# A change to a kernel

A Trainium2 kernel in Tile. Each change is traced through the code before it is run; then its result is given, and at the end why.

## The inputs

From the reference program:

~~~python
D_MODEL = 1024
BATCH = 1
SEQ = 512
DEPTH = 1
DA_HEADS = 4
DA_HEAD_DIM = 64
DA_V_DIM = 2 * DA_HEAD_DIM
DA_QK_WIDTH = DA_HEADS * 2 * DA_HEAD_DIM
DA_WIDTH = DA_HEADS * DA_V_DIM
Q_BLOCK = 128
HB_HEADS = 4
HB_HEAD_DIM = 64
HB_WIDTH = HB_HEADS * HB_HEAD_DIM
MAX_NEG_LOGIT = 80.0
GC_HEADS = 4
GC_KEY_DIM = 32
GC_VAL_DIM = 64
GC_KEY_WIDTH = GC_HEADS * GC_KEY_DIM
GC_WIDTH = GC_HEADS * GC_VAL_DIM
GC_GATE_RANK = 16
GC_GATE_NORMALIZER = 16.0
CHUNK = 64
N_BRANCH = 3
D_FF = 4 * D_MODEL
N_MOD = 6
EPS = 1e-6
IN_SIZES = (DA_QK_WIDTH, DA_QK_WIDTH, DA_WIDTH,
            HB_WIDTH, HB_WIDTH, HB_WIDTH, HB_WIDTH, HB_WIDTH,
            GC_KEY_WIDTH, GC_KEY_WIDTH, GC_WIDTH, GC_WIDTH,
            GC_GATE_RANK, GC_GATE_RANK,
            N_BRANCH * D_MODEL)
D_IN = (2 * DA_QK_WIDTH + DA_WIDTH + 5 * HB_WIDTH + 2 * GC_KEY_WIDTH + 2 * GC_WIDTH
        + 2 * GC_GATE_RANK + N_BRANCH * D_MODEL)
kernel_name = "hybrid_diffattn_hgrn2_gla_encoder"
def setup_inputs(seed: int = 0) -> dict:
    key = jax.random.key(seed)
    ks = jax.random.split(key, 21)
    nrm = lambda k, shape, scale: jax.random.normal(k, shape, jnp.float32) * scale
    gain = lambda k, shape: 1.0 + 0.05 * jax.random.normal(k, shape, jnp.float32)
    return {
        "x": nrm(ks[0], (BATCH, SEQ, D_MODEL), 1.0),
        "c": nrm(ks[1], (BATCH, D_MODEL), 1.0),
        "ada_w": nrm(ks[2], (DEPTH, D_MODEL, N_MOD * D_MODEL), 0.5 * D_MODEL ** -0.5),
        "ada_b": nrm(ks[3], (DEPTH, N_MOD * D_MODEL), 0.02),
        "norm_mix_g": gain(ks[4], (DEPTH, D_MODEL)),
        "norm_mlp_g": gain(ks[5], (DEPTH, D_MODEL)),
        "w_in": nrm(ks[6], (DEPTH, D_MODEL, D_IN), D_MODEL ** -0.5),
        "diff_lambda": nrm(ks[7], (DEPTH, 4, DA_HEAD_DIM), 0.1),
        "diff_subln_g": gain(ks[8], (DEPTH, DA_V_DIM)),
        "hgrn_lb_logits": nrm(ks[9], (DEPTH, 2, HB_WIDTH), 0.1),
        "hgrn_norm_g": gain(ks[10], (DEPTH, HB_HEAD_DIM)),
        "gla_gate_w2": nrm(ks[11], (DEPTH, 2, GC_GATE_RANK, GC_KEY_WIDTH), GC_GATE_RANK ** -0.5),
        "gla_gate_b": nrm(ks[12], (DEPTH, 2, GC_KEY_WIDTH), 0.1),
        "gla_norm_g": gain(ks[13], (DEPTH, GC_VAL_DIM)),
        "w_up_a": nrm(ks[14], (DEPTH, DA_WIDTH, D_MODEL), DA_WIDTH ** -0.5),
        "w_up_b": nrm(ks[15], (DEPTH, HB_WIDTH, D_MODEL), HB_WIDTH ** -0.5),
        "w_up_c": nrm(ks[16], (DEPTH, GC_WIDTH, D_MODEL), GC_WIDTH ** -0.5),
        "w_out": nrm(ks[17], (DEPTH, D_MODEL, D_MODEL), D_MODEL ** -0.5),
        "mlp_w1": nrm(ks[18], (DEPTH, D_MODEL, D_FF), D_MODEL ** -0.5),
        "mlp_w2": nrm(ks[19], (DEPTH, D_FF, D_MODEL), D_FF ** -0.5),
        "final_norm_g": gain(ks[20], (D_MODEL,)),
    }
def setup_inputs(seed=0):
    import zlib
    import numpy as np
    out = dict(_drawn_inputs(seed))
    spreads = {}
    factors = {'norm_mix_g': 3.859,
     'diff_lambda': 4.482,
     'diff_subln_g': 43.869,
     'hgrn_norm_g': 8.0,
     'gla_gate_w2': 3.248,
     'gla_gate_b': 8.0,
     'gla_norm_g': 8.0,
     'norm_mlp_g': 8.0}
    for name, (base, spread) in spreads.items():
        noise = np.random.default_rng([zlib.crc32(name.encode()), seed]).standard_normal(out[name].shape)
        drawn = base * np.exp(spread * noise) if base else spread * noise
        out[name] = __import__('jax').numpy.asarray(drawn.astype(out[name].dtype))
    for name, factor in factors.items():
        out[name] = (out[name] * factor).astype(out[name].dtype)
    return out
~~~

## The kernel

This version passes the check below. Parts that the changes do not touch are left out, as marked.

~~~python
from collections import deque
from contextlib import ExitStack, nullcontext
import numpy as np
import concourse.bass as bass
import concourse.tile as tile
from concourse import mybir
from concourse.masks import make_identity
from concourse._compat import with_exitstack
F32 = mybir.dt.float32
F32R = mybir.dt.float32r
U8 = mybir.dt.uint8
AF = mybir.ActivationFunctionType
# ... lines 13 to 15 left out
P = 128
S = 512
D = 1024
KT = D // P
# ... lines 20 to 25 stand in the diff
AQ, AK, AV = 0, 512, 1024
BQ, BFF, BFB, BI, BG = 1536, 1792, 2048, 2304, 2560
# ... lines 28 to 36 left out
@with_exitstack
def tile_trunk(ctx, tc, xT, cols, lam_p, w2blk, ada, slab, wtok, wlr, wck, wcq, wg, watt, wgate, wup_bc, wup_a, wout,
# ... lines 39 to 57 stand in the diff
        return pm.tile([P, S], F32, tag="mm", name=name)
    def ps_lv(name):
        return pl.tile([P, S], F32, tag="lv", name=name)
    def ps_ms(name):
        return pt.tile([P, S], F32, tag="ms", name=name)
    A.preload_act_table_set("natural_log_exp_and_others")
    warm = st("warm", mybir.dt.bfloat16)
    V.memset(warm, 0.0)
# ... lines 66 to 94 stand in the diff
    V.tensor_tensor(cs, C("c", 0, 8), ct, ALU.mult)
    x_t = []
    for k in range(KT):
        t = st(f"x{k}", pool=xp)
        nc.sync.dma_start(t, xT[k])
        x_t.append(t)
    def ada_unit(u, pool=None):
        accs = [sm.tile([P, 256], F32, tag="acc", name=f"acc{u}{i}", bufs=6) for i in range(2)]
        for i in range(2):
            w = (pool or wp).tile([P, 4, 256], F32, tag="wr", name=f"ada{u}{i}", bufs=6 if pool else 4)
            nc.sync.dma_start(w, ada[u, :, 4 * i:4 * i + 4, :])
            for k in range(4):
                kk = 4 * i + k
                acc = accs[k % 2]
                if kk < 2:
                    V.tensor_scalar(acc, w[:, k, :], cs[:, kk:kk + 1], None, ALU.mult)
                else:
                    V.scalar_tensor_tensor(acc, w[:, k, :], cs[:, kk:kk + 1], acc, ALU.mult, ALU.add)
        ps = ps_ms(f"adp{u}")
        for i in range(2):
# ... lines 115 to 120 stand in the diff
        A.activation(L[:, sl], L[:, sl], AF.Exp, scale=-0.5)
        if newton:
            t = st(name + "n", pool=pool)
            V.tensor_tensor(t[:, sl], L[:, sl], L[:, sl], ALU.mult)
            V.scalar_tensor_tensor(t[:, sl], ms[:, sl], EPS, t[:, sl], ALU.add, ALU.mult)
            V.tensor_scalar(t[:, sl], t[:, sl], -0.5, 1.5, ALU.mult, ALU.add)
            V.tensor_tensor(L[:, sl], L[:, sl], t[:, sl], ALU.mult)
        return L
    def split(src, name, pool=None, sl=slice(0, S), hi=None, lo=None, tag="t"):
        if hi is None:
            hi = pool.tile([P, S], F32R, tag=tag, name=name + "h")
            lo = pool.tile([P, S], F32R, tag=tag, name=name + "l")
        A.copy(hi[:, sl], src)
        V.tensor_tensor(lo[:, sl], src, hi[:, sl].bitcast(F32), ALU.subtract)
        return hi, lo
# ... lines 136 to 139 left out
    def pump(n):
        while queue and n > 0:
# ... lines 142 to 144 left out
            except StopIteration:
                queue.popleft()
    def need(gen):
# ... lines 148 to 154 stand in the diff
            lo = (pool or wp).tile(shape, F32R, tag="wl", name=name + "l")
            A.copy(hi, raw)
            (eng or V).tensor_tensor(lo, raw, hi.bitcast(F32), ALU.subtract)
        return hi, lo
    def mm3(ps, wh, wl, xh, xl, first, last):
        T.matmul(ps, wh, xh, start=first, stop=False)
        T.matmul(ps, wh, xl, start=False, stop=False)
        T.matmul(ps, wl, xh, start=False, stop=last)
    def square_sum(ms, src, name, first, last, eng, sls):
# ... lines 164 to 170 stand in the diff
            T.matmul(m[:, sl], onesD, lo[:, sl], start=False, stop=last)
    msx = ps_ms("msx")
    for k in range(KT):
        square_sum([msx], x_t[k], f"sq{k}", k == 0, k == KT - 1, G if k % 3 == 1 else V, [slice(0, S)])
    rx = rstd_of(msx, "rx")
    modc = const.tile([P, 48], F32, name="modc")
# ... lines 177 to 183 stand in the diff
        def first(k):
            ps = ada_unit(k, ad0)
# ... lines 186 to 189 left out
            hf = st(f"hf{k}")
# ... lines 191 to 194 left out
        ws = [first(0)]
        for k in range(KT):
            if k + 1 < KT:
                ws.append(first(k + 1))
            wh, wl = ws[k]
            for u in range(6):
                mm3(slab_ps[u], wh[:, u * P:(u + 1) * P], wl[:, u * P:(u + 1) * P], *hT[k], k == 0, k == KT - 1)
    def proj(src, name):
        wh, wl = weights(src, name, [P, KT, P])
        ps = ps_mm(name + "p")
# ... lines 205 to 208 left out
    def proj_tok(u, evac):
        parts = [weights(wtok[u, :, i * 4:(i + 1) * 4, :], f"wt{u}{i}", [P, 4, 256]) for i in range(2)]
        for t2 in range(2):
            ps = ps_mm(f"tp{u}{t2}")
            for e in range(2):
                t = t2 * 2 + e
                o = ps[:, e * 256:(e + 1) * 256]
                for k in range(KT):
                    wh, wl = (w[:, k % 4, :] for w in parts[k // 4])
                    hh, hl = (h[:, t * P:(t + 1) * P] for h in hT[k])
# ... lines 219 to 224 left out
    def sig_of(ps, name, pool=None):
        m, u = st(name + "m", pool=pool), st(name + "u", pool=pool)
        V.tensor_scalar(m, ps, 40.0, None, ALU.min)
        A.activation(u, m, AF.Exp)
        A.activation(u, u, AF.Ln, bias=one1[:, 0:1])
        G.tensor_tensor(m, m, u, ALU.subtract)
        A.activation(m, m, AF.Exp)
# ... lines 232 to 252 stand in the diff
    A.activation(lamv[:, 0:2], lamv[:, 0:2], AF.Exp)
# ... lines 254 to 274 stand in the diff
    vlp = zs.enter_context(pool_of("vlp", 2))
# ... lines 276 to 282 stand in the diff
    def hg_prep(ps, j, d, pool):
        n = f"hg{j}{d}"
        m, t, la, y, k = (st(n + s, pool=pool) for s in "mtayk")
        lbc, lc1 = lb[:, 2 * d + j:2 * d + j + 1], lb[:, 4 + 2 * d + j:4 + 2 * d + j + 1]
        V.tensor_scalar(m, ps, -80.0, None, ALU.max)
        V.tensor_scalar(t, ps, 40.0, 0.0, ALU.add, ALU.min)
        A.activation(y, m, AF.Exp, scale=-1.0)
        V.tensor_scalar(m, m, -40.0, None, ALU.max)
        V.tensor_scalar(k, y, E40, None, ALU.min)
        A.activation(la, k, AF.Ln, bias=one1[:, 0:1])
        G.tensor_tensor(m, m, la, ALU.add)
        G.tensor_tensor(la, t, la, ALU.subtract)
        A.activation(k, m, AF.Exp, scale=-1.0)
# ... lines 296 to 309 left out
        A.activation(m, m, AF.Exp, scale=-1.0)
        A.activation(la, m, AF.Ln, bias=one1[:, 0:1])
# ... lines 312 to 314 left out
    def scan_tile(n, pool, q, kf, kb, laf, lab, rows, vi, pairs, f_v, npump, done):
        st = lambda name: pool.tile([P, S], F32, tag="t", name=name)
        nh = len(rows)
        step = P // nh
        Pf, X = st(n + "P"), st(n + "X")
# ... lines 320 to 330 left out
        for li, B in enumerate(LEVELS):
# ... lines 332 to 350 left out
        ks = st(n + "ks")
# ... lines 352 to 406 left out
    def level_scores(n, B, ea, eb, rows, step, SC, mask, npump):
        for h, r0 in enumerate(rows):
            ps = ps_lv(f"{n}l{B}h{h}")
            for c in range(4):
                cc = slice(c * P, (c + 1) * P)
# ... lines 412 to 417 left out
    def head_norm(o, n, blk, g, extra, pool, dst):
        sq = st(n + "sq", pool=pool)
        A.activation(sq, o, AF.Square)
        ms = ps_ms(n + "ms")
        T.matmul(ms, blk, sq, start=True, stop=True)
# ... lines 423 to 431 left out
    cp = [ys.enter_context(pool_of(f"cp{i}", 12, "right")) for i in range(2)]
    hg = []
    for j in range(2):
# ... lines 435 to 439 left out
        hg.append((q, kf, kb, laf, lab))
    sg = [None] * 4
# ... lines 442 to 454 stand in the diff
            z = ps_mm(f"glz{d}")
            T.matmul(z, w2b[:, d, :], lr[0:32, :], start=True, stop=True)
            gl[d] = gl_prep(z, d, glp)
            yield
# ... lines 459 to 470 stand in the diff
    glp = cp[0]
    obc = [None] * 4
# ... lines 473 to 483 left out
    def gdone(pr, o):
        need(f_cg[pr])
        obc[2 + pr] = head_norm(o, f"Gn{pr}", blk64, C("g_gl"), sg[2 + pr], cp[0], op)
# ... lines 487 to 493 stand in the diff
    f_av = [later(proj_tok(2 + half, av_evac(half))) for half in range(2)]
    qk = [None] * 4
    def att_proj(hd):
# ... lines 497 to 507 stand in the diff
    scan_tile("G", glp, gl["q"], gl["k"], gl["k"], gl[0], gl[1], (0, 32, 64, 96), 1, (0, 1), f_cv, 2, gdone)
    for g in f_av + f_att:
        need(g)
    zs.close()
# ... lines 512 to 554 left out
    def merge_bc(m):
        ps = yield from proj(wgate[KT + m], f"gb{m}")
        gb = gate_of(ps, f"gbs{m}")
        ps = yield from proj(wgate[2 * KT + m], f"gc{m}")
        gc = gate_of(ps, f"gcs{m}")
        wh, wl = weights(wup_bc[m], f"ubc{m}", [P, 4, P])
        for b, g in ((0, gb), (2, gc)):
            ps = ps_mm(f"up{m}{b}")
# ... lines 563 to 576 stand in the diff
            mod_cols(ps, i, ADA_BLK[2 * u + i])
    for hd in range(4):
# ... lines 579 to 591 left out
        ps = yield from proj(wgate[m], f"ga{m}")
        gas[m] = gate_of(ps, f"gas{m}")
    for m in range(KT):
# ... lines 595 to 597 left out
        wh, wl = weights(wup_a[m], f"ua{m}", [P, 4, P])
        ps = ps_mm(f"upa{m}")
# ... lines 600 to 603 left out
        mh, ml = st(f"mgh{m}", F32R, mp), st(f"mgl{m}", F32R, mp)
        A.mul(mh, part[m], 0.5)
        V.scalar_tensor_tensor(ml, part[m], 0.5, mh.bitcast(F32), ALU.mult, ALU.subtract)
        mg.append((mh, ml))
# ... lines 608 to 732 stand in the diff
    return np.stack([w[:, s:s + n].reshape(-1, P, n).transpose(1, 0, 2) for s in starts])
def layout(x, c, ada_w, ada_b, norm_mix_g, norm_mlp_g, w_in, diff_lambda, diff_subln_g, hgrn_lb_logits, hgrn_norm_g,
           gla_gate_w2, gla_gate_b, gla_norm_g, w_up_a, w_up_b, w_up_c, w_out, mlp_w1, mlp_w2, final_norm_g):
# ... lines 736 to 752 left out
    mcols = [P * m for m in range(KT)]
    s = np.arange(P)
    blk = lambda b: (s[:, None] // b) == (s[None, :] // b)
# ... lines 756 to 761 stand in the diff
        wtok=_units(w, [BI, CV, AV, AV + 256], 256), wlr=_units(w, [CLR])[0], wck=_units(w, [CK])[0],
        wcq=_units(w, [CQ])[0], wg=_units(w, [BG, BG + P, CG, CG + P]),
# ... lines 764 to 771 stand in the diff
    from concourse.bass_utils import run_bass_kernel_spmd
    arrays = {k: np.ascontiguousarray(v) for k, v in layout(**{k: np.asarray(v) for k, v in inputs.items()}).items()}
    nc = bacc.Bacc("TRN2", target_bir_lowering=False, num_devices=1)
# ... lines 775 to 781 stand in the diff
    return np.ascontiguousarray(o.reshape(D, S).T).reshape(1, S, D)
~~~

## The check

Each version is built for the chip and then run in the instruction-level simulator with its race detector on. The run must end, and the outputs must be finite and agree with the reference within bounds. A version can fail by a data race, a semaphore race, a deadlock, NaN or inf, wrong values, a read of memory that it has not written, or a refusal by the build. The simulator fills memory that was never written with NaN and refuses most reads of bytes that still belong to an earlier tile. Tile gives a tile its slot at its first write; tiles of one tag take their slots in the order in which the code first writes them, while other ready work may be reordered; a deadlock over slots is found when the kernel is built. The race detector takes semaphore waits and drains, with what follows from them, as order. Queue order serves between TensorE's matmuls and transposes, except in the row-tile case below; on another engine it does not order a compute instruction's write after an earlier compute instruction's read, whatever the distance. It also counts as data races, when nothing orders them, two engines on one PSUM bank and 32-partition quadrant, reads included; two matmuls from different row tiles of one tiling mode into one bank and quadrant; and two Pool instructions in which different Q7 cores both read or both write the same 16 partitions, the cores being counted from each operand's start partition. A wait on an engine's compute instruction covers its earlier compute instructions. Most reads of SBUF or PSUM bytes last written under another tensor's name are refused, padding included.

## Change 1, to the kernel above

~~~diff
--- before.py
+++ after.py
@@ -20,6 +20,8 @@
 FF = 4096
 EPS = 1e-6
 LEVELS = (64, 32, 16, 8, 4, 2, 1)
+LD_W = LD_E = None
+LD_WM = LD_C = LD_N = LD_H = 200
 E40 = float(np.float32(np.exp(40.0)))
 BIG = 1e38
 LAM_INIT = 0.8 - 0.6 * 1.0
@@ -39,19 +41,21 @@
                w1, w2, negdist, lmask, bmask, outT):
     nc = tc.nc
     V, A, G, T = nc.vector, nc.scalar, nc.gpsimd, nc.tensor
+    def pool_of(name, n, side="left"):
+        return tc.tile_pool(name=name, bufs=n, side=side, reuse_waits="tile")
     const = ctx.enter_context(tc.tile_pool(name="const", bufs=1))
-    hp = ctx.enter_context(tc.tile_pool(name="hp", bufs=16))
     wp = ctx.enter_context(tc.tile_pool(name="wp", bufs=3))
-    gp = ctx.enter_context(tc.tile_pool(name="gp", bufs=7))
     xp = ctx.enter_context(tc.tile_pool(name="xp", bufs=8))
-    op = ctx.enter_context(tc.tile_pool(name="op", bufs=8))
-    vp = ctx.enter_context(tc.tile_pool(name="vp", bufs=4))
-    sm = ctx.enter_context(tc.tile_pool(name="sm", bufs=4))
+    ms_ = ExitStack()
+    c2 = ms_.enter_context(pool_of("c2", 1))
+    hp = ms_.enter_context(pool_of("hp", 16))
+    gp = ms_.enter_context(pool_of("gp", 7))
+    op = ms_.enter_context(pool_of("op", 8))
+    vp = ms_.enter_context(pool_of("vp", 4))
+    sm = ms_.enter_context(pool_of("sm", 4))
     pm = ctx.enter_context(tc.tile_pool(name="pm", bufs=3, space=PSUM))
     pl = ctx.enter_context(tc.tile_pool(name="pl", bufs=3, space=PSUM))
     pt = ctx.enter_context(tc.tile_pool(name="pt", bufs=2, space=PSUM))
-    def pool_of(name, n, side="left"):
-        return tc.tile_pool(name=name, bufs=n, side=side, reuse_waits="tile")
     def st(name, dt=F32, pool=None):
         return (pool or gp).tile([P, S], dt, tag="t", name=name)
     def ps_mm(name):
@@ -66,29 +70,29 @@
     wps = ps_mm("warm")
     for i in range(6):
         T.matmul(wps, warm[:, 0:P], warm, start=True, stop=True)
-    ident = const.tile([P, P], F32, name="ident")
+    ident = c2.tile([P, P], F32, name="ident")
     make_identity(nc, ident)
-    ones = const.tile([P, P], F32, name="ones")
+    ones = c2.tile([P, P], F32, name="ones")
     V.memset(ones, 1.0)
     onesD = const.tile([P, P], F32R, name="onesD")
     V.memset(onesD.bitcast(F32), 1.0 / D)
-    ones128 = const.tile([P, P], F32, name="ones128")
+    ones128 = c2.tile([P, P], F32, name="ones128")
     V.memset(ones128, 1.0 / P)
-    blk64 = const.tile([P, P], F32, name="blk64")
+    blk64 = c2.tile([P, P], F32, name="blk64")
     V.memset(blk64, 0.0)
     V.memset(blk64[0:64, 0:64], 1.0 / 64)
     V.memset(blk64[64:128, 64:128], 1.0 / 64)
     eps = const.tile([P, 1], F32, name="eps")
     V.memset(eps, EPS)
-    one1 = const.tile([P, 1], F32, name="one1")
+    one1 = c2.tile([P, 1], F32, name="one1")
     V.memset(one1, 1.0)
     col = const.tile([P, NCOL], F32, name="col")
     nc.sync.dma_start(col, cols)
     def C(name, i=0, n=1):
         f, w = COLS[name]
         return col[:, f + i:f + i + n]
-    cs = const.tile([P, 8], F32, name="cs")
-    ct = const.tile([P, 8], F32, name="ct")
+    cs = c2.tile([P, 8], F32, name="cs")
+    ct = c2.tile([P, 8], F32, name="ct")
     A.activation(ct, C("c", 0, 8), AF.Exp, scale=-1.0)
     V.tensor_scalar(ct, ct, BIG, 1.0, ALU.min, ALU.add)
     V.reciprocal(ct, ct)
@@ -115,6 +119,13 @@
             for j in range(2):
                 T.matmul(ps[:, 2 * i:2 * i + 2], accs[j][:, i * P:(i + 1) * P], ones[:, 0:2], start=j == 0, stop=j == 1)
         return ps
+    def rstd_into(y, t, ms):
+        A.activation(y, ms, AF.Ln, bias=eps[:, 0:1])
+        A.activation(y, y, AF.Exp, scale=-0.5)
+        V.tensor_tensor(t, y, y, ALU.mult)
+        V.scalar_tensor_tensor(t, ms, EPS, t, ALU.add, ALU.mult)
+        V.tensor_scalar(t, t, -0.5, 1.5, ALU.mult, ALU.add)
+        V.tensor_tensor(y, y, t, ALU.mult)
     def rstd_of(ms, name, sl=slice(0, S), pool=None, newton=False):
         L = st(name + "l", pool=pool)
         A.activation(L[:, sl], ms[:, sl], AF.Ln, bias=eps[:, 0:1])
@@ -148,7 +159,7 @@
         while gen in queue:
             pump(1)
     def weights(src, name, shape, eng=None, pool=None, high=True):
-        with tc.high_priority() if high else nullcontext():
+        with tc.high_priority(LD_W) if high else nullcontext():
             raw = wp.tile(shape, F32, tag="wr", name=name + "r", bufs=4)
             nc.sync.dma_start(raw, src)
             hi = (pool or wp).tile(shape, F32R, tag="wh", name=name + "h")
@@ -164,7 +175,10 @@
         hi, lo, sq = st(name + "h", F32R), st(name + "l", F32R), st(name + "s")
         al = slice(sls[0].start, sls[-1].stop)
         A.activation(hi[:, al], src[:, al], AF.Square)
-        eng.tensor_tensor(sq[:, al], src[:, al], src[:, al], ALU.mult)
+        if eng is A:
+            A.activation(sq[:, al], src[:, al], AF.Square)
+        else:
+            eng.tensor_tensor(sq[:, al], src[:, al], src[:, al], ALU.mult)
         V.tensor_tensor(lo[:, al], sq[:, al], hi[:, al].bitcast(F32), ALU.subtract)
         for m, sl in zip(ms, sls):
             T.matmul(m[:, sl], onesD, hi[:, sl], start=first, stop=False)
@@ -177,7 +191,7 @@
     def mod_cols(ps, i, blk):
         V.tensor_tensor(modc[:, blk:blk + 1], ps[:, 2 * i:2 * i + 1], C("ada_b", blk), ALU.add)
         return modc[:, blk:blk + 1]
-    amix = const.tile([P, 8], F32, name="amix")
+    amix = c2.tile([P, 8], F32, name="amix")
     hT = []
     slab_ps = [ps_mm(f"sl{u}") for u in range(3)] + [ps_lv(f"sl{u + 3}") for u in range(3)]
     with tc.tile_pool(name="ad0", bufs=6, side="right", reuse_waits="tile") as ad0:
@@ -232,21 +246,21 @@
         return m
     def gate_of(ps, name):
         u = st(name)
-        with tc.high_priority():
+        with tc.high_priority(LD_E):
             A.activation(u, ps, AF.Tanh, scale=0.5)
         return u
-    lbw = const.tile([P, 8], F32, name="lbw")
+    lbw = c2.tile([P, 8], F32, name="lbw")
     lg = C("lbl", 0, 4)
     V.tensor_tensor(lbw[:, 0:4], lg, lg, ALU.subtract)
     A.activation(lbw[:, 0:4], lbw[:, 0:4], AF.Exp)
     V.reciprocal(lbw[:, 4:8], lbw[:, 0:4])
     V.tensor_tensor(lbw[:, 0:4], lbw[:, 0:4], lbw[:, 4:8], ALU.mult)
-    lb = const.tile([P, 8], F32, name="lb")
+    lb = c2.tile([P, 8], F32, name="lb")
     V.tensor_tensor(lb[:, 0:4], lbw[:, 0:4], lbw[:, 0:4], ALU.subtract)
     V.tensor_scalar(lb[:, 4:8], lb[:, 0:4], -1.0, 1.0, ALU.mult, ALU.add)
-    lamt = const.tile([P, 256], F32, name="lamt")
+    lamt = c2.tile([P, 256], F32, name="lamt")
     nc.sync.dma_start(lamt, lam_p.partition_broadcast(P))
-    lamv = const.tile([P, 4], F32, name="lamv")
+    lamv = c2.tile([P, 4], F32, name="lamv")
     lv = lamt.rearrange("p (a b d) -> p a b d", a=2, b=2)
     V.tensor_tensor(lv[:, :, 0, :], lv[:, :, 0, :], lv[:, :, 1, :], ALU.mult)
     V.tensor_reduce(lamv[:, 0:2], lv[:, :, 0, :], AX.X, ALU.add)
@@ -254,21 +268,21 @@
     V.tensor_tensor(lamv[:, 2:3], lamv[:, 0:1], lamv[:, 1:2], ALU.subtract)
     neglam = lamv[:, 3:4]
     V.tensor_scalar(neglam, lamv[:, 2:3], LAM_INIT, -1.0, ALU.add, ALU.mult)
-    gsub = const.tile([P, 1], F32, name="gsub")
+    gsub = c2.tile([P, 1], F32, name="gsub")
     V.tensor_scalar(gsub, C("g_sub"), 1.0 - LAM_INIT, None, ALU.mult)
-    gb40 = const.tile([P, 2], F32, name="gb40")
+    gb40 = c2.tile([P, 2], F32, name="gb40")
     V.tensor_scalar(gb40, C("gate_b", 0, 2), 40.0, None, ALU.add)
-    masks = const.tile([P, 7, P], U8, name="masks")
+    masks = c2.tile([P, 7, P], U8, name="masks")
     for i in range(2):
         n = 4 - i
         t = st(f"lm{i}")
         nc.sync.dma_start(t[:, 0:n * P], lmask[:, 4 * i:4 * i + n, :])
         V.tensor_copy(masks[:, 4 * i:4 * i + n, :], t[:, 0:n * P].rearrange("p (l t) -> p l t", l=n))
-    bm = const.tile([P, 3, P], F32, name="bm")
+    bm = c2.tile([P, 3, P], F32, name="bm")
     nc.sync.dma_start(bm, bmask)
-    w2b = const.tile([32, 2, P], F32, name="w2b")
+    w2b = c2.tile([32, 2, P], F32, name="w2b")
     nc.sync.dma_start(w2b, w2blk)
-    nd = const.tile([P, 896], F32, name="nd")
+    nd = c2.tile([P, 896], F32, name="nd")
     nc.sync.dma_start(nd, negdist)
     zs = ExitStack()
     sgp = zs.enter_context(pool_of("sgp", 4))
@@ -276,7 +290,7 @@
     vals = [vlp.tile([P, 4, 256], F32, tag="v", name=f"val{i}") for i in range(2)]
     def v_evac(i):
         def f(t2, ps):
-            with tc.high_priority():
+            with tc.high_priority(LD_E):
                 A.copy(vals[i][:, t2 * 2:t2 * 2 + 2, :], ps.rearrange("p (t v) -> p t v", t=2))
         return f
     c3 = lambda t: t.rearrange("p (c t) -> p c t", c=4)
@@ -442,13 +456,13 @@
     def gsilu(i, src, n):
         ps = yield from proj(src, n)
         sg[i] = st(n + "s", pool=sgp)
-        with tc.high_priority():
+        with tc.high_priority(LD_E):
             A.copy(sg[i], ps)
     gl = {}
     def gl_gates():
         ps = yield from proj(wlr, "clr")
         lr = st("lr")
-        with tc.high_priority():
+        with tc.high_priority(LD_E):
             A.copy(lr[0:32, :], ps[0:32, :])
         yield
         for d in range(2):
@@ -459,12 +473,12 @@
     def gl_key():
         ps = yield from proj(wck, "ck")
         gl["k"] = st("ckv", pool=glp)
-        with tc.high_priority():
+        with tc.high_priority(LD_E):
             A.copy(gl["k"], ps)
     def gl_query():
         ps = yield from proj(wcq, "cq")
         gl["q"] = st("cqv", pool=glp)
-        with tc.high_priority():
+        with tc.high_priority(LD_E):
             A.mul(gl["q"], ps, 32 ** -0.5)
     f_bi = later(proj_tok(0, v_evac(0)))
     f_bg = [later(gsilu(i, wg[i], f"bg{i}")) for i in range(2)]
@@ -487,7 +501,7 @@
     av = [st(f"av{t}", pool=vp) for t in range(4)]
     def av_evac(half):
         def f(t2, ps):
-            with tc.high_priority():
+            with tc.high_priority(LD_E):
                 for e in range(2):
                     A.copy(av[t2 * 2 + e][:, half * 256:(half + 1) * 256], ps[:, e * 256:(e + 1) * 256])
         return f
@@ -497,11 +511,11 @@
         sc = 0.125 * 2.0 ** (2 * (hd + 1))
         ps = yield from proj(watt[hd], f"aq{hd}")
         qh, ql = st(f"qh{hd}", F32R, xp), st(f"ql{hd}", F32R, xp)
-        with tc.high_priority():
+        with tc.high_priority(LD_E):
             A.mul(qh, ps, sc)
             V.scalar_tensor_tensor(ql, ps, sc, qh.bitcast(F32), ALU.mult, ALU.subtract)
         ps = yield from proj(watt[4 + hd], f"ak{hd}")
-        with tc.high_priority():
+        with tc.high_priority(LD_E):
             kh, kl = split(ps, f"k{hd}", xp)
         qk[hd] = (qh, ql, kh, kl)
     f_att = [later(att_proj(0)), later(att_proj(1))]
@@ -563,14 +577,13 @@
             for k in range(2):
                 mm3(ps, wh[:, b + k, :], wl[:, b + k, :], *obc[b + k], k == 0, k == 1)
                 yield
-            with tc.high_priority():
+            with tc.high_priority(LD_E):
                 V.scalar_tensor_tensor(g, g, 1.0, ps, ALU.add, ALU.mult)
         pp = st(f"part{m}", pool=fp)
         G.tensor_tensor(pp, gb, gc, ALU.add)
         part.append(pp)
-        if m < 6:
-            ada_late(8 + 2 * m)
-            ada_late(9 + 2 * m)
+        ada_late(8 + 2 * m)
+        ada_late(9 + 2 * m)
     def ada_late(u):
         ps = ada_unit(u)
         for i in range(2):
@@ -608,125 +621,469 @@
     tc.keep_in_program_order(A.preload_act_table_set("natural_log_exp_and_others"))
     zs.close()
     ys.close()
+    ms_.close()
     gtm = lambda m: modc[:, 16 + m:17 + m]
     amlp = const.tile([P, 8], F32, name="amlp")
     V.scalar_tensor_tensor(amlp, modc[:, 32:40], 1.0, C("g_mlp", 0, 8), ALU.add, ALU.mult)
+    gp = ctx.enter_context(pool_of("gp2", 3))
+    h2p = ctx.enter_context(pool_of("h2p", 4))
+    wp2 = ctx.enter_context(pool_of("wp2", 1))
     HALF = (slice(0, 256), slice(256, 512))
     ALL = slice(0, S)
+    A11, A12, A22, S1, S2, S3, S4, A21 = range(8)
+    H = 256
     x1 = []
     for m in range(KT):
         t = st(f"x1_{m}", pool=xp)
         nc.sync.dma_start(t, xT[m])
         x1.append(t)
-    ms2 = [ps_lv(f"ms2{i}") for i in range(2)]
+    ms2 = [ps_ms(f"ms2{i}") for i in range(2)]
     def out_tile(m, sl, w):
         ps = ps_mm(f"ou{m}{sl.start}")
         for k in range(KT):
             mm3(ps[:, sl], w[0][:, k, :], w[1][:, k, :], mg[k][0][:, sl], mg[k][1][:, sl], k == 0, k == KT - 1)
         V.scalar_tensor_tensor(x1[m][:, sl], ps[:, sl], gtm(m), x1[m][:, sl], ALU.mult, ALU.add)
-    def stat(ms, m, sl):
+    def stat(ms, m, sl, eng=A):
         sls = [h for h in HALF if h.start >= sl.start and h.stop <= sl.stop]
-        square_sum([ms[HALF.index(h)] for h in sls], x1[m], f"q{ms[0].name}{m}{sl.start}", m == 0, m == KT - 1,
-                   G if m < 6 else V, sls)
-    for m in range(6):
+        square_sum([ms[HALF.index(h)] for h in sls], x1[m], f"q{ms[0].name}{m}{sl.start}", m == 0, m == KT - 1, eng, sls)
+    LATE = range(4, KT)
+    for m in range(LATE[0]):
         w = weights(wout[m], f"wo{m}", [P, KT, P])
         out_tile(m, ALL, w)
         if m > 0:
             stat(ms2, m - 1, ALL)
-    with tc.tile_pool(name="lp", bufs=2, reuse_waits="tile") as lp:
-        late = {m: weights(wout[m], f"wo{m}", [P, KT, P], pool=lp) for m in (6, 7)}
-        h2 = [tuple(hp.tile([P, S], F32R, tag="h", name=f"h2{p_}{k}") for p_ in "hl") for k in range(KT)]
-        for i, sl in enumerate(HALF):
-            out_tile(6, sl, late[6])
+    h2 = [[h2p.tile([P, 7, H], F32R, tag="f" + p_, name=f"h2{k}{p_}") for p_ in "hl"] for k in range(4)]
+    a21 = [wp2.tile([P, 4, H], F32R, tag="wt", name="a21" + p_, bufs=2) for p_ in "hl"]
+    ftp, tp, lps = ExitStack(), ExitStack(), ExitStack()
+    fta = ftp.enter_context(pool_of("fta", 4))
+    lp = [lps.enter_context(pool_of(f"lp{side}", 2, side)) for side in ("right", "left")]
+    late = {m: weights(wout[m], f"wo{m}", [P, KT, P], pool=lp[m // 6]) for m in LATE}
+    fa = [fta.tile([P, 2, H], F32, tag="f", name=f"fa{k}") for k in range(4)]
+    fb = []
+    def raw(k, f, n=1):
+        t, f = (fa[k], f) if f < 2 else (fb[k], f - 2)
+        return t[:, f:f + n, :] if n > 1 else t[:, f, :]
+    def parts(k, f, n=1):
+        if f == A21:
+            return [t[:, k, :] for t in a21]
+        return [t[:, f:f + n, :] if n > 1 else t[:, f, :] for t in h2[k]]
+    def hi_of(k, f, n=1, bias=None):
+        if bias is None:
+            A.copy(parts(k, f, n)[0], raw(k, f, n))
+        else:
+            A.activation(parts(k, f, n)[0], raw(k, f, n), AF.Identity, bias=bias)
+    def lo_of(k, f, n=1, bias=None):
+        hi, lo = parts(k, f, n)
+        if bias is None:
+            V.tensor_tensor(lo, raw(k, f, n), hi.bitcast(F32), ALU.subtract)
+        else:
+            V.scalar_tensor_tensor(lo, raw(k, f, n), bias, hi.bitcast(F32), ALU.add, ALU.subtract)
+    shf = lambda k: modc[:, 24 + k:25 + k]
+    shs = const.tile([P, 4], F32, name="shs")
+    V.tensor_tensor(shs, modc[:, 24:28], modc[:, 28:32], ALU.add)
+    def scaled(i, k, f):
+        V.scalar_tensor_tensor(raw(k % 4, f), x1[k][:, HALF[i]], amlp[:, k:k + 1], r2[i], ALU.mult, ALU.mult)
+    def small(name):
+        return gp.tile([P, H], F32, tag="c", name=name, bufs=4)
+    def rstd2(i):
+        r, t = small(f"r2{i}"), small(f"r2t{i}")
+        rstd_into(r, t, ms2[i][:, HALF[i]])
+        r2.append(r)
+    r2 = []
+    for i, sl in enumerate(HALF):
+        for m in LATE:
+            out_tile(m, sl, late[m])
+            if i == 0 and m == LATE[0]:
+                stat(ms2, m - 1, ALL)
+            elif m > LATE[0]:
+                stat(ms2, m - 1, sl)
+        if i == 0:
+            with tc.high_priority(LD_N):
+                stat(ms2, KT - 1, sl)
+                rstd2(i)
+                for k in range(4):
+                    for k2, f in ((k, A11), (k + 4, A12)):
+                        scaled(0, k2, f)
+                        hi_of(k, f, bias=shf(k2))
+                        lo_of(k, f, bias=shf(k2))
+    ring = [0]
+    def split_tiles(shape, name):
+        ring[0] += 1
+        p_ = wx if ring[0] % 4 == 0 else wp
+        return [p_.tile(shape, F32R, tag="w" + e, name=name + e) for e in "hl"]
+    def load(src, shape, name):
+        t = wp.tile(shape, F32, tag="wr", name=name, bufs=4)
+        nc.sync.dma_start(t, src)
+        return t
+    h1 = {}
+    def h1_tile(f):
+        p_ = h1b if f % 16 > 7 else h1a
+        h1[f] = [p_.tile([P, S], F32R, tag="h" + e, name=f"h1{f}{e}") for e in "hl"]
+    class Plain:
+        def __init__(self, u):
+            self.u, self.raw, self.w, self.ps, self.r = u, {}, {}, {}, {}
+        def load(self, j):
+            self.raw[j] = load(w1[self.u, :, 2 * j:2 * j + 2, :], [P, 2, 512], f"w1{self.u}r{j}")
+        def hi(self, j):
+            self.w[j] = split_tiles([P, 2, 512], f"w1{self.u}{j}")
+            A.copy(self.w[j][0], self.raw[j])
+        def lo(self, j):
+            V.tensor_tensor(self.w[j][1], self.raw[j], self.w[j][0].bitcast(F32), ALU.subtract)
+        def prod(self, i, j):
+            if j not in self.ps:
+                self.ps[j] = (ps_lv if j else ps_mm)(f"w1{self.u}p{j}")
+            wh, wl = self.w[j]
+            o = self.ps[j][:, HALF[i]]
+            for k in range(2):
+                for s in range(4):
+                    cc = slice(s * P, (s + 1) * P)
+                    xh, xl = parts(s, (A11, A12)[k] if i == 0 else (A21, A22)[k])
+                    T.matmul(o, wh[:, k, cc], xh, start=k == 0 and s == 0, stop=False, skip_group_check=True)
+                    T.matmul(o, wh[:, k, cc], xl, start=False, stop=False, skip_group_check=True)
+                    T.matmul(o, wl[:, k, cc], xh, start=False, stop=k == 1 and s == 3, skip_group_check=True)
+        def act(self, j):
+            f = 2 * self.u + j
+            h1_tile(f)
+            r = self.r[j] = st(f"r{f}")
+            A.activation(r, self.ps[j], AF.Relu)
+            A.activation(r, r, AF.Square)
+            A.copy(h1[f][0], r)
+        def out(self, j):
+            f = 2 * self.u + j
+            V.tensor_tensor(h1[f][1], self.r[j], h1[f][0].bitcast(F32), ALU.subtract)
+    class Unit:
+        def __init__(self, u):
+            self.u, self.name = u, f"w1{u}"
+            self.raw, self.t, self.w, self.ps, self.cp = {}, {}, {}, {}, {}
+        def load(self, j):
+            self.raw[j] = load(w1[self.u, :, 2 * j:2 * j + 2, :], [P, 2, 512], f"{self.name}r{j}")
+        def b(self, key):
+            return self.raw[int(key[2]) - 1][:, int(key[1]) - 1, :] if key[0] == "B" else self.t[key]
+        def sum(self, key):
+            if key in ("T1", "T3"):
+                t = wp2.tile([P, 2, 512], F32, tag="wt", name=self.name + key, bufs=2)
+                self.t.update({key: t[:, 0, :], {"T1": "T2", "T3": "T4"}[key]: t[:, 1, :]})
+            a, b_ = {"T1": ("B12", "B11"), "T2": ("B22", "T1"), "T3": ("B22", "B12"), "T4": ("B21", "T2")}[key]
+            V.tensor_tensor(self.t[key], self.b(a), self.b(b_), ALU.subtract)
+        def hi(self, key):
+            pair = next(k for k in (("B11", "B21"), ("T1", "T2"), ("T3", "T4"), ("B22",)) if key in k)
+            if key not in self.w:
+                if len(pair) == 2:
+                    ts = split_tiles([P, 2, 512], self.name + key)
+                else:
+                    ts = [vp2.tile([P, 1, 512], F32R, tag="v" + e, name=self.name + key + e) for e in "hl"]
+                self.w.update({k: [t[:, i, :] for t in ts] for i, k in enumerate(pair)})
+            A.copy(self.w[key][0], self.b(key))
+        def lo(self, key):
+            V.tensor_tensor(self.w[key][1], self.b(key), self.w[key][0].bitcast(F32), ALU.subtract)
+        def prod(self, i):
+            key, f, bank = {1: ("B11", A11, "X"), 2: ("B21", A12, "Y"), 3: ("B22", S4, "Z"), 4: ("T4", A22, "X"),
+                            5: ("T1", S1, "Z"), 6: ("T2", S2, "X"), 7: ("T3", S3, "X")}[i]
+            if bank not in self.ps:
+                self.ps[bank] = (ps_mm if bank == "X" else ps_lv)(self.name + bank)
+            ps = self.ps[bank][:, 0:H]
+            wh, wl = self.w[key]
+            for s in range(4):
+                cc = slice(s * P, (s + 1) * P)
+                xh, xl = parts(s, f)
+                T.matmul(ps, wh[:, cc], xh, start=i in (1, 2, 5) and s == 0, stop=False, skip_group_check=True)
+                T.matmul(ps, wh[:, cc], xl, start=False, stop=False, skip_group_check=True)
+                T.matmul(ps, wl[:, cc], xh, start=False, stop=s == 3, skip_group_check=True)
+        def copy(self, key, bank):
+            t = self.cp[key] = small(self.name + key)
+            A.copy(t, self.ps[bank][:, 0:H])
+        def add(self, i, j, bank, key):
+            V.tensor_tensor(self.r[j][:, HALF[i]], self.ps[bank][:, 0:H], self.cp[key], ALU.add)
+        def c11(self):
+            self.r = [st(f"r{2 * self.u + j}") for j in range(2)]
+            self.add(0, 0, "Y", "p1")
+        c22 = lambda self: self.add(1, 1, "X", "p5")
+        c12 = lambda self: self.add(0, 1, "Z", "u2")
+        def c21(self):
+            A.copy(self.r[0][:, HALF[1]], self.ps["X"][:, 0:H])
+        def relu(self, j):
+            V.scalar_tensor_tensor(self.r[j], self.r[j], 0.0, self.r[j], ALU.max, ALU.mult)
+        def act(self, j):
+            f = 2 * self.u + j
+            h1_tile(f)
+            A.copy(h1[f][0], self.r[j])
+        def out(self, j):
+            f = 2 * self.u + j
+            V.tensor_tensor(h1[f][1], self.r[j], h1[f][0].bitcast(F32), ALU.subtract)
+    class Down:
+        def __init__(self, g, m):
+            self.g, self.m, self.name, self.ps = g, m, f"w2{g}{m}", None
+        def load(self):
+            self.raw = load(w2[self.g, self.m], [P, KT, P], self.name + "r")
+        def hi(self):
+            self.w = split_tiles([P, KT, P], self.name)
+            A.copy(self.w[0], self.raw)
+        def lo(self):
+            V.tensor_tensor(self.w[1], self.raw, self.w[0].bitcast(F32), ALU.subtract)
+        def prod(self, ks=range(KT), sl=ALL):
+            if self.ps is None:
+                self.ps = ps_mm(self.name)
+            wh, wl = self.w
+            for k in ks:
+                xh, xl = h1[8 * self.g + k]
+                mm3(self.ps[:, sl], wh[:, k, :], wl[:, k, :], xh[:, sl], xl[:, sl], k == 0, k == KT - 1)
+        def out(self, sl=ALL):
+            x = x1[self.m][:, sl]
+            V.scalar_tensor_tensor(x, self.ps[:, sl], modc[:, 40 + self.m:41 + self.m], x, ALU.mult, ALU.add)
+    def pair_stat(m, sl):
+        hi, lo, sq = (h1a.tile([P, S], d, tag="h" + e, name=f"q{m}{sl.start}{e}")
+                      for e, d in (("h", F32R), ("l", F32R), ("h", F32)))
+        A.activation(hi[:, sl], x1[m][:, sl], AF.Square)
+        A.activation(sq[:, sl], x1[m][:, sl], AF.Square)
+        V.tensor_tensor(lo[:, sl], sq[:, sl], hi[:, sl].bitcast(F32), ALU.subtract)
+        return hi, lo
+    def pair_sum(m, sl, hl):
+        for ms, h in zip(ms3, HALF):
+            if h.start >= sl.start and h.stop <= sl.stop:
+                for i, t in enumerate(hl):
+                    T.matmul(ms[:, h], onesD, t[:, h], start=m == 0 and i == 0, stop=m == KT - 1 and i == 1)
+    plain = [Plain(u) for u in range(4)]
+    unit = {u: Unit(u) for u in range(4, 16)}
+    down = [[Down(g, m) for m in range(KT)] for g in range(4)]
+    with tc.high_priority(LD_WM):
+        for u in plain[:2]:
+            for j in range(2):
+                u.load(j)
+        for i in range(3):
+            plain[i // 2].hi(i % 2)
+            plain[i // 2].lo(i % 2)
+    ET = mybir.EngineType
+    sl = HALF[1]
+    with tc.manual_schedule(engines={ET.PE, ET.DVE, ET.Activation, ET.Pool}):
+        p0, p1, p2, p3 = plain
+        p0.prod(0, 0)
+        stat(ms2, KT - 1, sl)
+        p0.prod(0, 1)
+        rstd2(1)
+        lps.close()
+        h1a = ctx.enter_context(pool_of("h1a", 8, "right"))
+        wx = ctx.enter_context(pool_of("wx", 1, "right"))
+        ftb = ftp.enter_context(pool_of("ftb", 4))
+        fb = [ftb.tile([P, 6, H], F32, tag="f", name=f"fb{k}") for k in range(4)]
+        p1.hi(1)
+        p2.load(0)
+        p2.load(1)
+        def half1(k, f):
+            scaled(1, k + 4 * (f == A22), f)
+            hi_of(k, f, bias=shf(k + 4 * (f == A22)))
+            if late_lo:
+                lo_of(*late_lo.popleft())
+            late_lo.append((k, f, 1, shf(k + 4 * (f == A22))))
+        late_lo = deque()
+        for k in range(4):
+            half1(k, A21)
+        p1.prod(0, 0)
+        p1.lo(1)
+        for k in range(4):
+            half1(k, A22)
+        lo_of(*late_lo.popleft())
+        p1.prod(0, 1)
+        p3.load(0)
+        def form_s(k):
+            V.tensor_tensor(raw(k, S1), raw(k, A21), raw(k, A22), ALU.add)
+            V.tensor_tensor(raw(k, S2), raw(k, S1), raw(k, A11), ALU.subtract)
+            hi_of(k, S1, bias=shs[:, k:k + 1])
+            V.tensor_tensor(raw(k, S3), raw(k, A11), raw(k, A21), ALU.subtract)
+            hi_of(k, S2, bias=shf(k + 4))
+            V.tensor_tensor(raw(k, S4), raw(k, A12), raw(k, S2), ALU.subtract)
+            hi_of(k, S3, 2)
+            lo_of(k, S1, bias=shs[:, k:k + 1])
+            lo_of(k, S2, bias=shf(k + 4))
+            lo_of(k, S3, 2)
+        p0.prod(1, 0)
+        form_s(0)
+        p0.prod(1, 1)
+        p0.act(0)
+        p2.hi(0)
+        p0.out(0)
+        p2.lo(0)
+        p1.prod(1, 0)
+        p0.act(1)
+        p2.hi(1)
+        p0.out(1)
+        p2.lo(1)
+        form_s(1)
+        p1.prod(1, 1)
+        p1.act(0)
+        p1.out(0)
+        p3.load(1)
+        p2.prod(0, 0)
+        p2.prod(1, 0)
+        p1.act(1)
+        p3.hi(0)
+        p1.out(1)
+        p3.lo(0)
+        form_s(2)
+        p2.prod(0, 1)
+        p2.prod(1, 1)
+        p2.act(0)
+        p2.out(0)
+        p3.hi(1)
+        p3.lo(1)
+        form_s(3)
+        ftp.close()
+        h1b = ctx.enter_context(pool_of("h1b", 8))
+        vp2 = ctx.enter_context(pool_of("vp2", 1))
+        p3.prod(0, 0)
+        p3.prod(1, 0)
+        p2.act(1)
+        p2.out(1)
+        for m in range(2):
+            down[0][m].load()
+            down[0][m].hi()
+            down[0][m].lo()
+        p3.prod(0, 1)
+        p3.prod(1, 1)
+        p3.act(0)
+        p3.out(0)
+        unit[4].load(0)
+        unit[4].load(1)
+        unit[4].hi("B11")
+        unit[4].hi("B21")
+        unit[4].lo("B11")
+        unit[4].lo("B21")
+        unit[4].sum("T1")
+        unit[4].sum("T2")
+        def frame(L, U, a, b, N, na, nb):
+            turn = isinstance(L, Plain) or L.u % 4 == 3
+            ks = range(6) if turn else range(KT)
+            a.prod(ks)
+            if isinstance(L, Plain):
+                L.act(1)
+                L.out(1)
+            else:
+                L.c21()
+                L.relu(0)
+                L.act(0)
+                L.out(0)
+            U.hi("T1")
+            U.hi("T2")
+            U.lo("T1")
+            U.lo("T2")
+            U.hi("B22")
+            na.load()
+            nb.load()
+            b.prod(ks)
+            if turn:
+                a.prod(range(6, KT))
+                b.prod(range(6, KT))
+            U.sum("T3")
+            U.sum("T4")
+            U.lo("B22")
+            a.out()
+            U.hi("T3")
+            U.hi("T4")
+            U.lo("T3")
+            U.lo("T4")
+            if N:
+                N.load(0)
+                N.load(1)
+            U.prod(1)
+            b.out()
+            na.hi()
+            na.lo()
+            U.prod(5)
+            U.copy("p1", "X")
+            U.prod(6)
+            U.copy("p5", "Z")
+            U.prod(2)
+            U.copy("u2", "X")
+            if N:
+                N.hi("B11")
+                N.hi("B21")
+                N.lo("B11")
+                N.lo("B21")
+                N.sum("T1")
+                N.sum("T2")
+            U.prod(7)
+            U.c11()
+            nb.hi()
+            nb.lo()
+            U.prod(3)
+            U.c22()
+            U.prod(4)
+            U.c12()
+            U.relu(1)
+            U.act(1)
+            U.out(1)
+        L = p3
+        for u in range(4, 16):
+            g, i = divmod(u, 4)
+            a, b = down[g - 1][2 * i:2 * i + 2]
+            na, nb = down[g - (i < 3)][(2 * i + 2) % 8:(2 * i + 2) % 8 + 2]
+            frame(L, unit[u], a, b, unit.get(u + 1), na, nb)
+            L = unit[u]
+        ms3 = [ps_ms(f"ms3{i}") for i in range(2)]
+        dn = down[3]
+        sq = {}
+        def prep(m):
+            dn[m].hi()
+            dn[m].lo()
+        def norm(i):
+            r, t = small(f"r3{i}"), small(f"r3t{i}")
+            rstd_into(r, t, ms3[i][:, HALF[i]])
+            return r
+        def scale(i, r, m):
+            if m % 2 == 0:
+                sq["o"] = wp.tile([P, 2, H], F32, tag="wr", name=f"o{m}{i}", bufs=4)
+            V.scalar_tensor_tensor(sq["o"][:, m % 2, :], x1[m][:, HALF[i]], C("g_fin", m), r, ALU.mult, ALU.mult)
+            if m % 2:
+                nc.sync.dma_start(outT[m - 1:m + 1, :, HALF[i]].rearrange("m p t -> p m t"), sq["o"])
+        for i in range(2):
+            dn[i].prod(range(6))
+        L.c21()
+        L.relu(0)
+        L.act(0)
+        L.out(0)
+        for m in range(2, KT):
+            dn[m].load()
+        prep(2)
+        for i in range(2):
+            dn[i].prod(range(6, KT))
+            dn[i].out()
             if i == 0:
-                stat(ms2, 5, ALL)
-            out_tile(7, sl, late[7])
-            with tc.high_priority():
-                for m in (6, 7):
-                    stat(ms2, m, sl)
-                r2 = rstd_of(ms2[i], f"r2{i}", sl, newton=True)
-                for k in range(KT):
-                    hf = st(f"h2f{k}{i}")
-                    (G if k % 3 == 2 else V).tensor_tensor(hf[:, sl], x1[k][:, sl], r2[:, sl], ALU.mult)
-                    A.activation(hf[:, sl], hf[:, sl], AF.Identity, bias=modc[:, 24 + k:25 + k], scale=amlp[:, k:k + 1])
-                    split(hf[:, sl], "", sl=sl, hi=h2[k][0], lo=h2[k][1])
-    h1a = ctx.enter_context(pool_of("h1a", 8))
-    h1p = ctx.enter_context(pool_of("h1p", 24, "right"))
-    NE = 3
-    h1 = {}
-    def relu2(ps, f):
-        r = st(f"r{f}")
-        A.activation(r, ps, AF.Relu)
-        V.tensor_tensor(r, r, r, ALU.mult)
-        h1[f] = split(r, f"h1{f}", h1a if f % 16 < 4 else h1p)
-    def early():
-        ws = [weights(w1[f], f"w1{f}", [P, KT, P]) for f in range(NE)]
-        pss = [ps_mm(f"m1{f}") for f in range(NE)]
-        for sl in HALF:
-            for k in range(KT):
-                for f in range(NE):
-                    mm3(pss[f][:, sl], ws[f][0][:, k, :], ws[f][1][:, k, :], h2[k][0][:, sl], h2[k][1][:, sl],
-                        k == 0, k == KT - 1)
-        for f in range(NE):
-            relu2(pss[f], f)
-    def mlp1(f):
-        wh, wl = weights(w1[f], f"w1{f}", [P, KT, P])
-        ps = ps_mm(f"m1{f}")
-        for k in range(KT):
-            mm3(ps, wh[:, k, :], wl[:, k, :], *h2[k], k == 0, k == KT - 1)
-        relu2(ps, f)
-    gtf = lambda m: modc[:, 40 + m:41 + m]
-    ms3 = [ps_lv(f"ms3{i}") for i in range(2)]
-    def mlp2(g, m, sl, ws):
-        ps = ps_mm(f"m2{g}{m}{sl.start}")
-        for k in range(16):
-            wh, wl = ws[k]
-            hh, hl = h1[16 * g + k]
-            mm3(ps[:, sl], wh, wl, hh[:, sl], hl[:, sl], k == 0, k == 15)
-        V.scalar_tensor_tensor(x1[m][:, sl], ps[:, sl], gtf(m), x1[m][:, sl], ALU.mult, ALU.add)
-    def w2u(g, m):
-        ws = [weights(w2[g, m, i], f"w2{g}{m}{i}", [P, 8, P]) for i in range(2)]
-        return [(ws[k // 8][0][:, k % 8, :], ws[k // 8][1][:, k % 8, :]) for k in range(16)]
-    def w2_late(m):
-        ws = []
-        with tc.high_priority():
-            for i in range(2):
-                raw = wp.tile([P, 8, P], F32, tag="wr", name=f"w2l{m}{i}r", bufs=4)
-                nc.sync.dma_start(raw, w2[1, m, i])
-                for j in range(2):
-                    hi, lo = split(raw[:, 4 * j:4 * j + 4, :].rearrange("p k n -> p (k n)"), f"w2l{m}{i}{j}", hp, tag="h")
-                    ws += [(hi[:, k * P:(k + 1) * P], lo[:, k * P:(k + 1) * P]) for k in range(4)]
-        return ws
-    early()
-    for f in range(NE, 16):
-        mlp1(f)
-        if f in (6, 8, 10, 12):
-            ada_late(20 + (f - 6) // 2)
-    for m in range(8):
-        mlp2(0, m, ALL, w2u(0, m))
-    for f in range(16, 32):
-        mlp1(f)
-    for m in range(6):
-        mlp2(1, m, ALL, w2u(1, m))
-        if m > 0:
-            stat(ms3, m - 1, ALL)
-    late = {m: w2_late(m) for m in (6, 7)}
-    for i, sl in enumerate(HALF):
-        mlp2(1, 6, sl, late[6])
-        if i == 0:
-            stat(ms3, 5, ALL)
-        mlp2(1, 7, sl, late[7])
-        with tc.high_priority():
-            for m in (6, 7):
-                stat(ms3, m, sl)
-            r3 = rstd_of(ms3[i], f"r3{i}", sl, newton=True)
-            for m in range(KT):
-                if m % 2 == 0:
-                    o = st(f"o{m}{i}").rearrange("p (m t) -> p m t", m=2)
-                (G if m % 3 == 2 else V).tensor_tensor(o[:, m % 2], x1[m][:, sl], r3[:, sl], ALU.mult)
-                A.mul(o[:, m % 2], o[:, m % 2], C("g_fin", m))
-                if m % 2:
-                    nc.sync.dma_start(outT[m - 1:m + 1, :, sl].rearrange("m p t -> p m t"), o)
+                prep(3)
+        for m in range(2, 6):
+            dn[m].prod()
+            prep(m + 2)
+            sq[m - 2] = pair_stat(m - 2, ALL)
+            if m > 2:
+                pair_sum(m - 3, ALL, sq[m - 3])
+            dn[m].out()
+        h0, h1_ = HALF
+        dn[6].prod(sl=h0)
+        pair_sum(3, ALL, sq[3])
+        sq[4] = pair_stat(4, ALL)
+        sq[5] = pair_stat(5, ALL)
+        dn[6].out(h0)
+        sq[6] = pair_stat(6, h0)
+        dn[7].prod(sl=h0)
+        pair_sum(4, ALL, sq[4])
+        pair_sum(5, ALL, sq[5])
+        dn[7].out(h0)
+        sq[7] = pair_stat(7, h0)
+        dn[6].prod(sl=h1_)
+        pair_sum(6, h0, sq[6])
+        pair_sum(7, h0, sq[7])
+        r = norm(0)
+        dn[6].out(h1_)
+        sq[6] = pair_stat(6, h1_)
+        dn[7].prod(sl=h1_)
+        pair_sum(6, h1_, sq[6])
+        for m in range(KT):
+            scale(0, r, m)
+            if m == 3:
+                dn[7].out(h1_)
+                sq[7] = pair_stat(7, h1_)
+                pair_sum(7, h1_, sq[7])
+        r = norm(1)
+        for m in range(KT):
+            scale(1, r, m)
 ADA_BLK = [b for j in range(8) for b in (8 + j, j)] + list(range(16, 24)) + \
     [b for j in range(8) for b in (32 + j, 24 + j)] + list(range(40, 48))
 def _units(w, starts, n=P):
@@ -756,6 +1113,8 @@
     lmask = np.stack([blk(2 * b) & ~blk(b) for b in LEVELS[1:]] + [blk(1)], 1).astype(f32)
     bmask = np.stack([(s[:, None] // 64) == (s[None, :] // 64)] +
                      [(s[:, None] // 32) == (2 * p + s[None, :] // 64) for p in range(2)], 1).astype(f32)
+    w1 = mlp_w1[0].reshape(2, 4, P, 16, 2, P).transpose(3, 2, 4, 0, 1, 5).reshape(16, P, 4, 512)
+    w2 = mlp_w2[0].reshape(4, KT, P, KT, P).transpose(0, 3, 2, 1, 4)
     negdist = -np.abs(s[:, None] - np.arange(896)[None, :] + 384).astype(f32)
     return dict(
         xT=x[0].T.reshape(KT, P, S), cols=cols, lam_p=diff_lambda[0].reshape(256), w2blk=w2blk, ada=ada, slab=slab,
@@ -764,8 +1123,7 @@
         watt=_units(w, [AQ + P * i for i in range(4)] + [AK + P * i for i in range(4)]),
         wgate=_units(w, [GT + P * i for i in range(24)]),
         wup_bc=_units(up_b, mcols), wup_a=_units(w_up_a[0], mcols), wout=_units(w_out[0], mcols),
-        w1=_units(mlp_w1[0], [P * f for f in range(32)]),
-        w2=mlp_w2[0].reshape(2, 2, 8, P, 8, P).transpose(0, 4, 1, 3, 2, 5),
+        w1=w1, w2=w2,
         negdist=negdist, lmask=lmask, bmask=bmask)
 def kernel(**inputs):
     import concourse.bacc as bacc
@@ -775,7 +1133,7 @@
     aps = {k: nc.dram_tensor(k, a.shape, mybir.dt.from_np(a.dtype), kind="ExternalInput").ap()
            for k, a in arrays.items()}
     aps["outT"] = nc.dram_tensor("outT", (KT, P, S), F32, kind="ExternalOutput").ap()
-    with tile.TileContext(nc) as tc:
+    with tile.TileContext(nc, schedule_with_timeline_sim=True) as tc:
         tile_trunk(tc, **aps)
     r = run_bass_kernel_spmd(nc, [arrays], core_ids=[0])
     o = np.asarray(r.results[0]["outT"])
~~~

### Trace

1. Hunks in order.
- Globals: `LD_*` priorities.
- Pools: `c2, hp, gp, op, vp, sm` move under `ms_`; small constants move from `const` to `c2`.
- `rstd_into` added; `weights` takes `LD_W`; `square_sum` accepts ScalarE.
- Evacuations take `LD_E`.
- `merge_bc` calls `ada_late` for all eight m.
- The MLP is rewritten: `ms_.close()`, then `gp2, h2p, wp2, fta, lp, h1a, wx, ftb, h1b, vp2`; tiles `h2` [P,7,256] and `a21`; classes `Plain`, `Unit`, `Down`; `manual_schedule` over PE, DVE, Activation, Pool; `ms3` moves to tag "ms".
- `w1` and `w2` get new layouts; `TileContext` takes a timeline flag.

2. Are all modulation columns written? `ada_late(8 + 2 * m)` and `ada_late(9 + 2 * m)` for m = 0..7 give units 8..23, two blocks each. With `first(k)` covering 0..7, all 48 columns are written before `amlp` and `shs` read them. Closed.

3. Does anything read `c2` after `ms_.close()`? The tail uses `onesD`, `eps`, `col`, `modc`, all in `const`. `one1`, `ones` and `blk64` are not read there. Where `mp` lives, which holds `mg`, is in left-out lines, so its placement against `lp` cannot be judged here.

4. Is the block product right? `w1` is reshaped so row 2*j+Kh holds K-half Kh of output block j, and `b("B21")` gives raw[0][:,1,:]. T1 = B12-B11, T2 = B22-T1, T3 = B22-B12, T4 = B21-T2. S2 = S1-A11, S3 = A11-A21, S4 = A12-S2. X holds P1, then P1+P6, +P7, +P4; Z holds P5, then P5+P3; Y holds P2. C11 = Y+p1, C22 = X+p5 taken before P4, C12 = Z+u2, C21 = X at the end: the seven-product form. The biases are `shs` for S1, `shf(k+4)` for S2 and none for S3 and S4, which matches the subtractions. Values hold.

5. Space in the last phase, in bytes per partition. wp: (4+3+3)*4096 = 40960. xp 16384. gp2: 3*2048+4*1024 = 10240. h2p: 2*4*7168 = 57344. wp2 8192. h1b 32768. vp2 4096. h1a 32768. wx 8192. Together 210944, plus `const` (onesD 512, modc 192, three small tiles of 32 each, and `col`, whose `NCOL` is not printed). The limit is about 212,800, so roughly 1,000 bytes remain for `col`, roughly 89 columns or 356 bytes by the names used. It fits, provided nothing unseen stays open.

6. Raw ring "wr", four slots. p0 and p1 fill it; p2.load(0) and (1) follow p0's `hi` and `lo`; p3.load(0) and (1) follow p1's. d00 and d01 reuse p2's slots, and unit 4's two loads reuse p3's. In a frame, `N.load(0)` and `N.load(1)` come after `U.sum("T4")` and `U.lo("B22")`, the last readers of U's raws. No blockage.

7. Split ring "wh"/"wl". `p_ = wx if ring[0] % 4 == 0 else wp` gives three slots in `wp` and one in `wx`. Numbering the calls: 1 p0.0, 2 p0.1, 3 p1.0, 4 p1.1 (wx), 5 p2.0, 6 p2.1, 7 p3.0, 8 p3.1 (wx), 9 d00, 10 d01, 11 unit 4's B11/B21, 12 its T1/T2 (wx). Each `wp` request finds a released slot: 5 after `p0.prod(1, 0)`, 6 after `p0.prod(1, 1)`, 7 after `p1.prod(1, 0)`. 9 to 11 follow p2's and p3's products. `wx` is entered before call 4.

8. Frame u=4: call 13 is T3/T4, 14 is na (d02), 15 is N's B11/B21 for unit 5, 16 is nb (d03, wx). 13 takes d00's slot after `a.prod(range(6, KT))`. 14 takes d01's after b's. 15 comes after `U.prod(2)`, so call 11 is free. 16 needs `wx`, whose T1/T2 ended with `U.prod(6)`. Frame 4 passes.

9. Frame u=5. A frame makes five split calls (T1/T2, T3/T4, na, N's B, nb) but the selector has period four; do the slots still line up? Live at entry in `wp`: 14 (a) and 15 (unit 5's B11/B21); 13 is dead. `wx` holds 16 (b).
- 17, T1/T2: `wp`, takes 13's slot.
- 18, T3/T4: `wp`, takes 14's slot after `a.prod`.
- 19, na: 19 % 4 = 3, so `wp`.

At `na.hi()` only `U.prod(1)` has gone before in program order. The three `wp` slots hold 15 (`U.prod(2)` still reads B21), 17 (`U.prod(5)`, `U.prod(6)`) and 18 (`U.prod(7)`, `U.prod(4)`). `wx` is free, since b's product is done, but call 19 does not ask it.

10. Can later work free a slot while `na.hi()` waits? `na.hi()` is `A.copy(self.w[0], self.raw)` on ScalarE. `manual_schedule` names Activation and PE; its exact semantics are not printed, but the name and the hand-placed order indicate that each listed engine keeps its written order. ScalarE's next instruction is `U.copy("p1", "X")`. TensorE may run `U.prod(5)`, which needs only T1 and bank Z. `U.prod(6)` then accumulates into bank X, which `U.copy("p1", "X")` must have read first, so it waits on ScalarE.

Slot 17 needs `U.prod(6)`. Slot 15 needs `U.prod(2)`, behind it on TensorE. Slot 18 needs products 7 and 4, further behind. The cycle is therefore: na.hi waits for a slot, the slot for prod(6), prod(6) for copy p1, and copy p1 for na.hi. It does not depend on which free slot the allocator would prefer, as none is free.

11. Is the count of five correct? `hi` allocates once per pair through `key not in self.w`; "B22" goes to `vp2`; `Down.hi` allocates once. Nothing resets `ring`, and no `bufs` override appears in `split_tiles`, so `wp`'s 3 stands. The count holds.

12. Remaining places. "wt": `a21`'s last read is `p3.prod(1, 1)`, ahead of unit 4's `sum("T1")`; later T1 and T3 alternate cleanly. PSUM "mm": a, b and X make three; "lv": Y and Z make two. `pair_stat` takes two "hh" slots of eight; its own subtract frees one and `pair_sum` the other, in time. No fault there.

13. Weighing. The arithmetic, the space and the other rings hold as far as the lines show. The "wh"/"wl" request 19 in the second frame has no slot that can be released under the written order. A slot deadlock is found when the kernel is built, ahead of any simulated value. The forecast is a deadlock at `na.hi()` of frame u=5; the doubt lies in the unseen semantics of manual scheduling.

Verdict before the run: it deadlocks (chance of passing: 10 in 100).

### Result

The version deadlocked.

~~~text
DeadlockException: Deadlock detected!
Tile w204h_6306 (needed by I-6308, InstTensorCopy from kernel.py::820) is waiting for a slot of tag 'wh' of pool 'wp' (bufs=3); all of that tag's slots are held by w15B11h_6149, w15T1h_6239, w15T3h_6282.
Tile w206r_6453 (needed by I-6454, InstDMACopy from kernel.py::716) is waiting for a slot of tag 'wr' of pool 'wp' (bufs=4); all of that tag's slots are held by w16r0_6288, w16r1_6290, w204r_6248, w205r_6250.
If the tiles on a line above must be live at the same time, raise bufs= for their tag or give some of them another tag.
  line 1136, in kernel: with tile.TileContext(nc, schedule_with_timeline_sim=True) as tc:
~~~

## Trying a fix

Steps 9 and 10 found this. `w204h` is request 19, and `w15B11h`, `w15T1h` and `w15T3h` are requests 15, 17 and 18 in `wp`. `w206r`, held up by `w204r`, follows. Repair: choose `wx` by role, since its slot stands free.

~~~diff
--- before.py
+++ after.py
@@ -707,8 +707,6 @@
                         hi_of(k, f, bias=shf(k2))
                         lo_of(k, f, bias=shf(k2))
-    ring = [0]
-    def split_tiles(shape, name):
-        ring[0] += 1
-        p_ = wx if ring[0] % 4 == 0 else wp
+    def split_tiles(shape, name, extra=False):
+        p_ = wx if extra else wp
         return [p_.tile(shape, F32R, tag="w" + e, name=name + e) for e in "hl"]
     def load(src, shape, name):
@@ -726,5 +724,5 @@
             self.raw[j] = load(w1[self.u, :, 2 * j:2 * j + 2, :], [P, 2, 512], f"w1{self.u}r{j}")
         def hi(self, j):
-            self.w[j] = split_tiles([P, 2, 512], f"w1{self.u}{j}")
+            self.w[j] = split_tiles([P, 2, 512], f"w1{self.u}{j}", self.u % 2 == 1 and j == 1)
             A.copy(self.w[j][0], self.raw[j])
         def lo(self, j):
@@ -770,5 +768,5 @@
             if key not in self.w:
                 if len(pair) == 2:
-                    ts = split_tiles([P, 2, 512], self.name + key)
+                    ts = split_tiles([P, 2, 512], self.name + key, "B11" in pair)
                 else:
                     ts = [vp2.tile([P, 1, 512], F32R, tag="v" + e, name=self.name + key + e) for e in "hl"]
~~~

`wx` serves p1.1, p3.1, then every B11/B21 pair, each after its predecessor's last product. In `wp`, T1/T2 take the old T3/T4 slot, T3/T4 take a's, na takes b's, and nb takes T1/T2's after `U.prod(6)`. The tail needs at most three `wp` slots. Space is unchanged. The remaining risk is a numeric or race fault that the build deadlock hid, or one in left-out lines. Chance of passing: 80 in 100.

The patched version passed the check.

The run confirms that no deadlock over slots remains and that the outputs agree with the reference; the patched version was not run on a chip. The patch cures the fault: only the choice of pool changes, so the written order of the engines stays. It gives up the rotation by counter, and each next B11/B21 pair now waits for `U.prod(2)` even if a `wp` slot is free earlier. The printed code shows no other place to mend.

## Why change 1 failed

The rule that decides the case is that a tile keeps its slot until its last reader, and that under `manual_schedule` a waiting first write holds up what is written after it on its listed engine. The second half comes from step 10's reading of `manual_schedule`. Before the change the MLP took its weight pairs from `wp` through `weights`, except those of `w2_late`, which came from `hp`. All of it stood outside any manual schedule, so ready work could be reordered.

On a chip. The build stops while the instructions are being ordered, so no program exists and nothing reaches a chip.

The trace in hindsight. Steps 8 to 11 decided it, and their numbering of requests holds.

Step 10 rested on a reading of `manual_schedule`, that each listed engine keeps its written order; the result bears that out for ScalarE and TensorE in this frame. Step 5's 89 columns rested on the unprinted `NCOL`, and step 3 left `mp` open; the patched version keeps the same pools and passed. The "wr" wait was not forecast; it likely follows from the same stall.

To carry over. When a change rotates tiles between two pools by a request counter and fixes the engine order by hand, number the requests for several trips of the loop, above all where the requests per trip and the rotation's period differ. Check at each request that the chosen pool has a free slot, or a holder whose last reader does not itself wait for that request, directly or through another engine.
